# A change to a kernel

A Trainium2 kernel in raw Bass. Each change is traced through the code before it is run; then its result is given, and at the end why.

## The inputs

From the reference program:

~~~python
D_MODEL = 1024
BATCH = 1
SEQ = 1024
DEPTH = 1
CONV_WIDTH = 3
D_CONV = D_MODEL
CONV_GROUPS = 16
RET_HEADS = 4
RET_QK_DIM = D_MODEL // RET_HEADS
RET_V_DIM = 2 * D_MODEL // RET_HEADS
D_RET_QK = RET_HEADS * RET_QK_DIM
D_RET_V = RET_HEADS * RET_V_DIM
CHUNK = 128
ROPE_BASE = 10000.0
EPS = 1e-6
SPLITS = (D_CONV, D_CONV, D_CONV, D_CONV, D_RET_QK, D_RET_QK, D_RET_V, D_RET_V, D_MODEL, D_MODEL)
D_IN = sum(SPLITS)
kernel_name = "hybrid_shortconv_retention_gated_merge"
_drawn_inputs = setup_inputs
def setup_inputs(seed: int = 0) -> dict:
    key = jax.random.key(seed)
    ks = jax.random.split(key, 10)
    f32 = jnp.float32
    x = jax.random.normal(ks[0], (BATCH, SEQ, D_MODEL), f32)
    norm_g = 1.0 + 0.01 * jax.random.normal(ks[1], (DEPTH, D_MODEL), f32)
    w_in = jax.random.normal(ks[2], (DEPTH, D_MODEL, D_IN), f32) * D_MODEL ** -0.5
    conv_w = jax.random.normal(ks[3], (DEPTH, CONV_WIDTH, D_CONV), f32) * CONV_WIDTH ** -0.5
    conv_b = 0.01 * jax.random.normal(ks[4], (DEPTH, D_CONV), f32)
    w_a_out = jax.random.normal(ks[5], (DEPTH, D_CONV, D_MODEL), f32) * D_CONV ** -0.5
    w_b_out = jax.random.normal(ks[6], (DEPTH, D_RET_V, D_MODEL), f32) * D_RET_V ** -0.5
    w_o = jax.random.normal(ks[7], (DEPTH, D_MODEL, D_MODEL), f32) * D_MODEL ** -0.5
    final_g = 1.0 + 0.01 * jax.random.normal(ks[8], (D_MODEL,), f32)
    return {"x": x, "norm_g": norm_g, "w_in": w_in, "conv_w": conv_w, "conv_b": conv_b,
            "w_a_out": w_a_out, "w_b_out": w_b_out, "w_o": w_o, "final_g": final_g}
def setup_inputs(seed=0):
    import zlib
    import numpy as np
    out = dict(_drawn_inputs(seed))
    spreads = {}
    factors = {'norm_g': 6.154, 'conv_b': 200.0, 'final_g': 200.0, 'w_b_out': 8.0}
    for name, (base, spread) in spreads.items():
        noise = np.random.default_rng([zlib.crc32(name.encode()), seed]).standard_normal(out[name].shape)
        drawn = base * np.exp(spread * noise) if base else spread * noise
        out[name] = __import__('jax').numpy.asarray(drawn.astype(out[name].dtype))
    for name, factor in factors.items():
        out[name] = (out[name] * factor).astype(out[name].dtype)
    return out
~~~

## The kernel

This version passes the check below. Parts that the changes do not touch are left out, as marked.

~~~python
from contextlib import ExitStack
import numpy as np
import concourse.bass as bass
from concourse import mybir
F32 = mybir.dt.float32
F32R = mybir.dt.float32r
BF16 = mybir.dt.bfloat16
ACT = mybir.ActivationFunctionType
ALU = mybir.AluOpType
P = 128
D = 1024
T = 1024
KT = D // P
TT = T // P
BANK = 512
BANKS = 8
BLOCK = 1024
HEADS = 4
QK = D // HEADS
DQ = QK // P
V = 2 * D // HEADS
ET = V // P
CHUNK = P
EPS = 1e-6
HALF = T // 2
# ... lines 26 to 55 stand in the diff
    freq = (10000.0 ** (-(np.arange(0, QK, 2, dtype=np.float32) / np.float32(QK)).astype(np.float64)))
# ... lines 57 to 69 left out
    return rope, table.astype(np.float32), np.eye(P, dtype=np.float32)
# ... lines 71 to 77 stand in the diff
        return stack.enter_context(nc.sbuf_tensor(name, shape, dt))
    def sem(name):
        return held.enter_context(nc.semaphore(name))
    w_hi = sb(held, "w_hi", [P, RING, BLOCK], F32R)
    w_lo = sb(held, "w_lo", [P, RING, BLOCK], F32R)
    w_raw = sb(held, "w_raw", [P, RAW, BLOCK], F32)
    ident = sb(held, "ident", [P, P], F32)
# ... lines 85 to 88 left out
    rms_var, rms_scale, minus_half = (small[:, n * TT:(n + 1) * TT] for n in range(3))
    square_sum = small[:, 3 * TT:4 * TT]
    eps = small[:, 4 * TT:4 * TT + 1]
# ... lines 92 to 109 stand in the diff
            with ExitStack() as s2:
                u_pad = sb(s2, "u_pad", [P, T + CONV - 1], F32)
# ... lines 112 to 116 left out
        with ExitStack() as s:
# ... lines 118 to 123 left out
            state_hi = sb(s, "state_hi", [P, 2, DQ * V], F32R)
            state_lo = sb(s, "state_lo", [P, 2, DQ * V], F32R)
# ... lines 126 to 129 left out
            with ExitStack() as s2:
                rope_sb = sb(s2, "rope_sb", [P, 2, T], F32)
                turn_1 = sb(s2, "turn_1", [P, T], F32)
# ... lines 133 to 153 stand in the diff
        table[:, 0:P], table[:, P:P + 1], table[:, P + 1:P + 2], table[:, P + 2:P + 3], table[:, P + 3:P + 4])
    raw_in = [sem(f"raw_in{n}") for n in range(RAW)]
    hi_ready = sem("hi_ready")
    parts_ready = sem("parts_ready")
    block_done = sem("block_done")
# ... lines 159 to 178 stand in the diff
    mixed_out = sem("mixed_out")
    rope_in = sem("rope_in")
    turn_step = sem("turn_step")
# ... lines 182 to 188 stand in the diff
    state_ready = sem("state_ready")
    o_square_ready = sem("o_square_ready")
    o_var_ready = sem("o_var_ready")
# ... lines 192 to 197 stand in the diff
    merged_ready = sem("merged_ready")
# ... lines 199 to 202 left out
    last_square_ready = sem("last_square_ready")
    last_var_ready = sem("last_var_ready")
    last_scale_ready = sem("last_scale_ready")
    result_ready = sem("result_ready")
    result_out = sem("result_out")
    CONV_STEPS, TURN_STEPS = 5, 6
    OUT_TILES = HALF // P
    def pair(j):
        return psum[:, 2 * j:2 * j + 2, :].rearrange("p b n -> p (b n)")
    block = held.enter_context(nc.Block())
    @block.sync
    def _(sp):
        def load_block(b, offset):
# ... lines 216 to 246 stand in the diff
        with sp.Fori(0, KT // 2) as i:
# ... lines 248 to 251 left out
                    sp.dma_start(mixed_a_d[2 * i + j // 2], mixed_a[:, j // 2, :]).then_inc(mixed_out, 16)
# ... lines 253 to 282 stand in the diff
# ... lines 283 to 290 left out
            with sp.Fori(0, YB_BLOCKS // RING - 1) as i:
                for j in range(RING):
# ... lines 293 to 298 stand in the diff
                sp.wait_ge(result_out, 16 * OUT_TILES)
            sp.dma_start(result[:, :, :], x_rows[half * OUT_TILES:(half + 1) * OUT_TILES].rearrange("t p n -> p t n"))\
                .then_inc(result_in, 16)
            for k in range(OUT_BLOCKS):
                if first + YB_BLOCKS + k + RAW + 2 < STREAM:
                    load_block(0, first + YB_BLOCKS + k)
# ... lines 305 to 313 stand in the diff
        pool.memset(ones[:, :], 1.0).then_inc(pool_consts, 1)
# ... lines 315 to 326 stand in the diff
            pool.wait_ge(o_square_ready, TT * h + (n + 1))
# ... lines 328 to 330 left out
# ... lines 331 to 354 stand in the diff
            n = offset
# ... lines 356 to 387 stand in the diff
            act.wait_ge(conv_step, CONV_STEPS * c + 3)
            nc.scalar.activation(u_pad[:, CONV - 1:], pair(0), ACT.Copy).then_inc(pair_read[0], 1)
            split_hi(4 * c, CONV_0 + 3)
            split_hi(4 * c, CONV_0 + 4)
            act.wait_ge(block_done, 4 * c + (RING + CONV_0 + 3))
            act.wait_ge(conv_step, CONV_STEPS * c + 4)
            nc.scalar.activation(gate_zb[:, :], pair(2), ACT.Sigmoid).then_inc(sig_c_ready, 1)
# ... lines 395 to 421 left out
        with act.Fori(0, HEADS) as h:
            for j in range(4):
                split_hi(HEAD_BLOCKS * h, HEAD_0 + j + 2)
                if j % 2:
                    for d, part in enumerate((turn_1, turn_2)):
                        dst = (q_hi, k_hi)[j // 2]
                        act.wait_ge(turn_step, 2 * TURN_STEPS * h + (TURN_STEPS * (1 + j // 2) + (3, 5)[d]))
                        nc.scalar.activation(dst[:, d, :], part[:, :], ACT.Copy).then_inc(turn_hi_ready, 1)
            for s in range(4):
                split_hi(HEAD_BLOCKS * h, HEAD_0 + 4 + s + 2)
            for t in range(TT):
                if t < BANKS - 1:
                    act.wait_ge(bank_full[t], full_head(t, h, 0))
                else:
                    act.wait_ge(block_done, HEAD_BLOCKS * h + (RING + HEAD_0 + HEAD_BLOCKS))
# ... lines 437 to 460 stand in the diff
            nc.scalar.activation(o_hi[:, e % RING, :], o_raw[:, e % RING, :], ACT.Copy).then_inc(o_hi_ready, 1)
        split_o_hi(0, 0)
        split_o_hi(0, 1)
        for half in range(2):
# ... lines 465 to 474 left out
            for k in range(KT):
                act.wait_ge(merged_ready, half * KT + k + 1)
                if half and k == 0:
                    act.wait_ge(block_done, RING + LAST_0 + HALF_BLOCKS)
                nc.scalar.activation(m_hi[:, k, :], merged[:, k, :], ACT.Copy).then_inc(m_hi_ready, 1)
                if first + YB_BLOCKS + k + 2 < STREAM:
                    split_hi(0, first + YB_BLOCKS + k + 2)
                if half == 0 and k >= OUT_BLOCKS - 2:
                    split_o_hi(0, YB_BLOCKS + k - (OUT_BLOCKS - 2))
            for t in range(OUT_TILES):
                act.wait_ge(pair_read[t], last_read(t, half, 3))
                if half or t:
                    act.wait_ge(last_square_ready, half * OUT_TILES + t)
                nc.scalar.activation(unused_last[:, :], result[:, t, :], ACT.Square,
                                     accum_out=square_sum[:, t % 2:t % 2 + 1]).then_inc(last_square_ready, 1)
    @block.vector
    def _(dve):
        def split_lo(b, offset):
            n = offset
# ... lines 494 to 530 stand in the diff
# ... lines 531 to 535 left out
            dve.wait_ge(pair_read[0], c + (READ_CONV + 1))
            dve.wait_ge(block_done, 4 * c + (RING + CONV_0 + 2))
# ... lines 538 to 598 left out
        def score(h, n):
# ... lines 600 to 609 left out
            nc.vector.tensor_tensor(score_lo[:, n % 2, :], at[:, 0:P], score_hi[:, n % 2, :].bitcast(F32),
                                    ALU.subtract).then_inc(pair_read[0], 1)
        def new_state(h, n):
            for b in (2, 3):
                dve.wait_ge(bank_full[b], full_head(b, h, 1 + n))
            if n == 0:
                made = nc.vector.tensor_copy(state[:, :], pair(1))
            else:
# ... lines 618 to 631 stand in the diff
# ... lines 632 to 640 left out
# ... lines 641 to 666 stand in the diff
                split_lo(0, first + j + 2)
            dve.wait_ge(gates_back, 32 * (half + 1))
            n0 = half * KT
            def gated(k):
                if k < BANKS - 1:
                    dve.wait_ge(bank_full[k], full_last(k, half, 0))
# ... lines 673 to 691 left out
            for k in range(1, KT):
                add_mixed(k)
                if first + YB_BLOCKS + k + 1 < STREAM:
                    split_lo(0, first + YB_BLOCKS + k + 1)
# ... lines 696 to 701 stand in the diff
            dve.wait_ge(final_in, 16)
            def add_x(t):
                dve.wait_ge(bank_full[2 * t], full_last(2 * t, half, 1))
                if t < OUT_TILES - 1:
                    dve.wait_ge(bank_full[2 * t + 1], full_last(2 * t + 1, half, 1))
# ... lines 707 to 720 left out
    def _(pe):
        def product(dst, left, right, start, stop, l=slice(None), r=slice(None)):
            (l_hi, l_lo), (r_hi, r_lo) = left, right
# ... lines 724 to 736 stand in the diff
                    last = product(psum[:, 2 * j + part, :], (w_hi[:, slot, w], w_lo[:, slot, w]),
                                   (hi[:, k, t], lo[:, k, t]), k == 0, k == KT - 1)
            last.then_inc(block_done, 1)
        def row_blocks(b, n, read):
            for s in range(4):
                pe.wait_ge(parts_ready, b + (n + s + 1))
                slot = (n + s) % RING
                for kk in range(2):
                    k = 2 * s + kk
                    for t in range(TT):
                        if k == 0 and t % 2 == 0:
                            pe.wait_ge(pair_read[t // 2], read(t // 2))
                        rows, c = slice(t * P, (t + 1) * P), slice(kk * V, (kk + 1) * V)
                        last = product(psum[:, t, :], (h_hi[:, k, rows], h_lo[:, k, rows]),
                                       (w_hi[:, slot, c], w_lo[:, slot, c]), k == 0, k == KT - 1)
                        if k == KT - 1 and t < BANKS - 1:
# ... lines 753 to 781 stand in the diff
            return slice(n * P, (n + 1) * P)
        def scores(h, n):
            bank = n % 2
            pe.wait_ge(pair_read[0], head_read(0, h, 3 + max(n - 1, 0)))
# ... lines 786 to 801 left out
        def rows(h, n):
# ... lines 803 to 807 left out
            if n:
                pe.wait_ge(state_ready, (TT - 1) * h + n)
                for d in range(DQ):
                    c = slice(d * V, (d + 1) * V)
                    last = product(psum[:, bank, :], (q_hi[:, d, chunk(n)], q_lo[:, d, chunk(n)]),
                                   (state_hi[:, (n - 1) % 2, c], state_lo[:, (n - 1) % 2, c]), False, d == DQ - 1)
# ... lines 814 to 820 stand in the diff
            last.then_inc(bank_full[bank], 1)
        pe.wait_ge(ident_ready, 1)
        with pe.Fori(0, HEADS) as h:
            for j in range(4):
                channel_block(HEAD_BLOCKS * h, HEAD_0 + j, j, head_read(j, h, 0), h_hi, h_lo)
            row_blocks(HEAD_BLOCKS * h, HEAD_0 + 4, lambda j: head_read(j, h, 1))
# ... lines 827 to 832 stand in the diff
            for n in range(TT):
# ... lines 834 to 836 left out
                if n + 1 < TT - 1:
# ... lines 838 to 844 stand in the diff
            pe.wait_ge(o_ready, 4 * i + (half * YB_BLOCKS + e + 1))
# ... lines 846 to 855 left out
        for half in range(2):
# ... lines 857 to 880 left out
def weight_stream(w_in, w_a, w_b, w_o):
    def channels(w, c0):
        return w[:, c0:c0 + P].reshape(KT, P, P).transpose(1, 0, 2).reshape(P, BLOCK)
    def columns(w, c0):
        return [w[2 * s * P:(2 * s + 2) * P, c0:c0 + V].reshape(2, P, V).transpose(1, 0, 2).reshape(P, BLOCK)
                for s in range(4)]
# ... lines 887 to 894 stand in the diff
        blocks += [channels(w_in, ga0 + d * P), channels(w_a, d * P)]
# ... lines 896 to 901 stand in the diff
# ... lines 902 to 904 left out
    rope, table, identity = constants()
# ... lines 906 to 909 left out
        "columns": np.ascontiguousarray(np.concatenate([a.reshape(KT, P).T for a in per_tile], axis=1)),
# ... lines 911 to 923 left out
~~~

## The check

Each version is built for the chip and then run in the instruction-level simulator with its race detector on. The run must end, and the outputs must be finite and agree with the reference within bounds. A version can fail by a data race, a semaphore race, a deadlock, NaN or inf, wrong values, a read of memory that it has not written, or a refusal by the build. The simulator fills memory that was never written with NaN and refuses most reads of bytes that still belong to an earlier tile.

## Change 1, to the kernel above

~~~diff
--- before.py
+++ after.py
@@ -26,30 +26,34 @@
 CONV = 3
 RING = 4
 RAW = 2
-GB_BLOCKS, SILU_BLOCKS, CONV_BLOCKS, MIX_BLOCKS = KT, 4 * HEADS, 4 * KT, 2 * KT
-HEAD_BLOCKS, YB_BLOCKS, OUT_BLOCKS = 8, HEADS * ET, KT
-SILU_0 = GB_BLOCKS
-CONV_0 = SILU_0 + SILU_BLOCKS
+X_RING = 4
+GB_BLOCKS, CONV_BLOCKS, MIX_BLOCKS = KT, 4 * KT, 2 * KT
+HEAD_BLOCKS, YB_BLOCKS, OUT_BLOCKS = 8 + ET, HEADS * ET, KT
+SILU_0 = 8
+CONV_0 = GB_BLOCKS
 MIX_0 = CONV_0 + CONV_BLOCKS
 HEAD_0 = MIX_0 + MIX_BLOCKS
 LAST_0 = HEAD_0 + HEADS * HEAD_BLOCKS
 HALF_BLOCKS = YB_BLOCKS + OUT_BLOCKS
 STREAM = LAST_0 + 2 * HALF_BLOCKS
 READ_GB = 1
-READ_SILU = READ_GB + GB_BLOCKS // 4
-READ_CONV = READ_SILU + 2 * HEADS
+READ_CONV = READ_GB + GB_BLOCKS // 4
 READ_MIX = READ_CONV + KT
 READ_HEAD = READ_MIX + MIX_BLOCKS // 4
 RET_READS = [TT, TT - 1, TT, TT]
+HEAD_READS = [n + 4 for n in RET_READS]
+SILU_PAIR = [3, 0, 1, 2]
 def head_read(j, h, n):
-    return (3 + RET_READS[j]) * h + (READ_HEAD + n)
+    return HEAD_READS[j] * h + (READ_HEAD + n)
 def ret_read(j, h, n):
-    return head_read(j, h, 3 + n + 1)
+    return head_read(j, h, (4 if j == 3 else 3) + n + 1)
+def silu_reads(m):
+    return 4 if m == 0 else HEAD_READS[SILU_PAIR[m]]
 def last_read(j, half, n):
-    return READ_HEAD + HEADS * (3 + RET_READS[j]) + 3 * half + n
+    return READ_HEAD + HEADS * HEAD_READS[j] + 3 * half + n
 def full_head(bank, h, n):
     uses = [4, 4, TT - 1, TT - 1, 4, 4, 4, 4][bank]
-    return uses * h + n if bank == 7 else (1 + uses) * h + (HEADS + n + 1)
+    return uses * h + n if bank == 7 else (1 + uses) * h + (n + 1)
 def full_last(bank, half, n):
     return full_head(bank, HEADS, 0) + 2 * half + n
 def constants():
@@ -71,7 +75,7 @@
 def build(nc, x_t, x_rows, columns, weights, final_g, rope, head_table, identity, out):
     gate_b_d = nc.dram_tensor("gate_b_scratch", (KT, P, T), F32, kind="Internal").ap()
     mixed_a_d = nc.dram_tensor("mixed_a_scratch", (KT, P, T), F32, kind="Internal").ap()
-    silu_d = nc.dram_tensor("silu_scratch", (HEADS, TT, P, V), F32, kind="Internal").ap()
+    silu_d = nc.dram_tensor("silu_scratch", (HEADS * ET, P, T), F32, kind="Internal").ap()
     o_d = nc.dram_tensor("o_scratch", (2, HEADS * ET, P, HALF), F32, kind="Internal").ap()
     held = ExitStack()
     def sb(stack, name, shape, dt):
@@ -92,18 +96,19 @@
     psum = held.enter_context(nc.psum_tensor("psum", [P, BANKS, BANK], F32))
     def g_col(k):
         return cols[:, k:k + 1]
+    with ExitStack() as s:
+        rows_raw = sb(s, "rows_raw", [P, TT, D], F32)
+        diagonal = sb(s, "diagonal", [P, TT, P], F32)
+        ones = sb(s, "ones", [P, P], F32)
     with ExitStack() as upper:
         h_hi = sb(upper, "h_hi", [P, KT, T], F32R)
         h_lo = sb(upper, "h_lo", [P, KT, T], F32R)
         with ExitStack() as s:
-            x_raw = sb(s, "x_raw", [P, KT, T], F32)
-            squares = sb(s, "squares", [P, KT, T], F32)
-            ones = sb(s, "ones", [P, P], F32)
-            diagonal = sb(s, "diagonal", [P, TT, P], F32)
-        with ExitStack() as s:
+            xg_hi = sb(s, "xg_hi", [P, KT, T], F32R)
+            xg_lo = sb(s, "xg_lo", [P, KT, T], F32R)
+            x_raw = sb(s, "x_raw", [P, X_RING, T], F32)
             gate_b = sb(s, "gate_b", [P, 4, T], F32)
-            sig_z = sb(s, "sig_z", [P, TT, V], F32)
-            silu_z = sb(s, "silu_z", [P, TT, V], F32)
+            factors = sb(s, "factors", [P, T], F32)
         with ExitStack() as s:
             y_hi = sb(s, "y_hi", [P, KT, T], F32R)
             y_lo = sb(s, "y_lo", [P, KT, T], F32R)
@@ -133,21 +138,22 @@
                 turn_2 = sb(s2, "turn_2", [P, T], F32)
             with ExitStack() as s2:
                 state = sb(s2, "state", [P, DQ * V], F32)
-                silu_in = sb(s2, "silu_in", [P, 2, V], F32)
                 o_t = sb(s2, "o_t", [P, 2, ET, P], F32)
                 o_rows = sb(s2, "o_rows", [P, V], F32)
                 table = sb(s2, "table", [P, P + 4], F32)
                 unused = sb(s2, "unused", [P, V], BF16)
+                silu_z = sb(s2, "silu_z", [P, T], F32)
     with ExitStack() as last:
-        o_raw = sb(last, "o_raw", [P, RING, HALF], F32)
-        o_hi = sb(last, "o_hi", [P, RING, HALF], F32R)
-        o_lo = sb(last, "o_lo", [P, RING, HALF], F32R)
         m_hi = sb(last, "m_hi", [P, KT, HALF], F32R)
         m_lo = sb(last, "m_lo", [P, KT, HALF], F32R)
         merged = sb(last, "merged", [P, KT, HALF], F32)
+        result = sb(last, "result", [P, 4, D], F32)
+        o_raw = sb(last, "o_raw", [P, RING, HALF], F32)
+        silu_raw = sb(last, "silu_raw", [P, RING, HALF], F32)
+        o_hi = sb(last, "o_hi", [P, RING, HALF], F32R)
+        o_lo = sb(last, "o_lo", [P, RING, HALF], F32R)
         gate_b_in = sb(last, "gate_b_in", [P, KT, HALF], F32)
         mixed_in = sb(last, "mixed_in", [P, KT, HALF], F32)
-        result = sb(last, "result", [P, 4, D], F32)
         final_sb = sb(last, "final_sb", [P, D], F32)
         unused_last = sb(last, "unused_last", [P, D], BF16)
     decay, key_decay, xi_mean, xi, chunk_decay = (
@@ -159,20 +165,23 @@
     bank_full = [sem(f"bank_full{b}") for b in range(BANKS)]
     pair_read = [sem(f"pair_read{j}") for j in range(BANKS // 2)]
     consts_in = sem("consts_in")
-    x_in = [sem(f"x_in{k}") for k in range(KT)]
+    ident_in = sem("ident_in")
+    x_in = [sem(f"x_in{n}") for n in range(X_RING)]
+    rows_in = [sem(f"rows_in{t}") for t in range(TT)]
     pool_consts = sem("pool_consts")
     ident_ready = sem("ident_ready")
+    xg_hi_ready = sem("xg_hi_ready")
+    xg_ready = sem("xg_ready")
     squares_ready = sem("squares_ready")
-    sums_full = sem("sums_full")
+    var_ready = sem("var_ready")
     rms_ready = sem("rms_ready")
     diag_ready = sem("diag_ready")
-    rms_full = sem("rms_full")
+    factors_full = sem("factors_full")
     h_scaled = sem("h_scaled")
     h_hi_ready = sem("h_hi_ready")
-    h_ready = sem("h_ready")
+    h_ready = [sem(f"h_ready{n}") for n in range(2)]
+    gate_b_ready = sem("gate_b_ready")
     gate_b_out = sem("gate_b_out")
-    sig_z_ready = sem("sig_z_ready")
-    silu_out = sem("silu_out")
     sig_c_ready = sem("sig_c_ready")
     conv_step = sem("conv_step")
     y_ready = sem("y_ready")
@@ -182,7 +191,8 @@
     turn_hi_ready = sem("turn_hi_ready")
     v_hi_ready = sem("v_hi_ready")
     table_in = sem("table_in")
-    silu_back = [sem(f"silu_back{n}") for n in range(2)]
+    sig_z_ready = sem("sig_z_ready")
+    silu_out = sem("silu_out")
     score_made = sem("score_made")
     score_hi_ready = sem("score_hi_ready")
     state_hi_ready = sem("state_hi_ready")
@@ -192,6 +202,8 @@
     o_scale_ready = sem("o_scale_ready")
     o_out = [sem(f"o_out{n}") for n in range(2)]
     o_back = [sem(f"o_back{n}") for n in range(RING)]
+    silu_back = [sem(f"silu_back{n}") for n in range(RING)]
+    o_gated = sem("o_gated")
     o_hi_ready = sem("o_hi_ready")
     o_ready = sem("o_ready")
     gates_back = sem("gates_back")
@@ -216,31 +228,45 @@
             n = offset + RAW + 2
             sp.wait_ge(parts_ready, b + (n - RAW + 1))
             sp.dma_start(w_raw[:, n % RAW, :], weights[b + n]).then_inc(raw_in[n % RAW], 16)
-        sp.sem_inc(gate_b_out, 4 * 16)
-        sp.sem_inc(silu_out, TT * 16)
+        sp.sem_inc(silu_out, 16)
         sp.sem_inc(mixed_out, 2 * 16)
         for n in range(2):
             sp.sem_inc(o_out[n], 16)
-        sp.dma_start(x_raw[:, 0, :], x_t[0]).then_inc(x_in[0], 16)
-        sp.dma_start(ident[:, :], identity).then_inc(consts_in, 16)
+        def load_x(n):
+            sp.dma_start(x_raw[:, n % X_RING, :], x_t[n % KT]).then_inc(x_in[n % X_RING], 16)
+        def load_rows(t):
+            sp.dma_start(rows_raw[:, t, :], x_rows[t]).then_inc(rows_in[t], 16)
+        load_x(0)
         sp.dma_start(cols[:, :], columns).then_inc(consts_in, 16)
-        for k in range(1, KT):
-            sp.dma_start(x_raw[:, k, :], x_t[k]).then_inc(x_in[k], 16)
-        for n in range(RAW):
-            sp.dma_start(w_raw[:, n, :], weights[n]).then_inc(raw_in[n], 16)
-        for n in range(2):
-            load_block(0, n - 2)
-        with sp.Fori(0, GB_BLOCKS // 4) as i:
-            for j in range(4):
-                load_block(4 * i, j)
-                sp.wait_ge(pair_read[j], i + (READ_GB + 1))
-                sp.dma_start(gate_b_d[4 * i + j], gate_b[:, j, :]).then_inc(gate_b_out, 16)
-        with sp.Fori(0, HEADS) as g:
-            for s in range(4):
-                load_block(4 * g, SILU_0 + s)
-            for t in range(TT):
-                sp.wait_ge(pair_read[t // 2], 2 * g + (READ_SILU + t % 2 + 1))
-                sp.dma_start(silu_d[g, t], silu_z[:, t, :]).then_inc(silu_out, 16)
+        sp.dma_start(w_raw[:, 0, :], weights[0]).then_inc(raw_in[0], 16)
+        for k in range(1, X_RING):
+            load_x(k)
+        for k in range(X_RING, KT):
+            sp.wait_ge(xg_ready, k - X_RING + 1)
+            load_x(k)
+        sp.dma_start(w_raw[:, 1, :], weights[1]).then_inc(raw_in[1], 16)
+        sp.dma_start(ident[:, :], identity).then_inc(ident_in, 16)
+        for t in range(TT // 2):
+            load_rows(t)
+        load_block(0, -2)
+        for t in range(TT // 2, TT):
+            load_rows(t)
+        load_block(0, -1)
+        for k in range(X_RING):
+            sp.wait_ge(xg_ready, k + X_RING + 1)
+            load_x(KT + k)
+        load_block(0, 0)
+        for k in range(X_RING, KT):
+            sp.wait_ge(h_ready[k % 2], (k - X_RING) // 2 + 1)
+            load_x(KT + k)
+        for b in range(GB_BLOCKS):
+            if b:
+                load_block(0, b)
+            if b < 4:
+                sp.wait_ge(gate_b_ready, b + 1)
+            else:
+                sp.wait_ge(pair_read[b - 4], READ_GB + 2)
+            sp.dma_start(gate_b_d[b], gate_b[:, b % 4, :]).then_inc(gate_b_out, 16)
         with sp.Fori(0, KT) as c:
             for j in range(4):
                 load_block(4 * c, CONV_0 + j)
@@ -253,30 +279,41 @@
         with sp.Fori(0, HEADS) as h:
             for n in range(2):
                 sp.wait_ge(o_out[n], 64 * h + 16)
+            sp.wait_ge(silu_out, 64 * h + 16)
             sp.wait_ge(mixed_out, (2 + KT) * 16)
             sp.dma_start(rope_sb[:, :, :], rope.rearrange("c p t -> p c t")).then_inc(rope_in, 16)
-            for j in range(HEAD_BLOCKS):
+            def store_silu(m):
+                j = SILU_PAIR[m]
+                sp.wait_ge(pair_read[j], head_read(j, h, silu_reads(m)))
+                sp.dma_start(silu_d[ET * h + m], silu_z[:, :]).then_inc(silu_out, 16)
+            def store_o(n):
+                sp.wait_ge(pair_read[3], ret_read(3, h, n))
+                at = (n % 4) * P
+                sp.dma_start(o_d[n // 4].rearrange("(h e) p c -> h p e c", e=ET)[h, :, :, at:at + P],
+                             o_t[:, n % 2, :, :]).then_inc(o_out[n % 2], 16)
+            for j in range(SILU_0):
                 load_block(HEAD_BLOCKS * h, HEAD_0 + j)
                 if j == 5:
                     sp.wait_ge(turn_step, 2 * TURN_STEPS * h + 3 * TURN_STEPS)
                     sp.wait_ge(turn_hi_ready, 4 * h + 4)
                     sp.dma_start(table[:, :], head_table[h]).then_inc(table_in, 16)
-                    for n in range(2):
-                        sp.dma_start(silu_in[:, n, :], silu_d[h, n]).then_inc(silu_back[n], 16)
-            for n in range(TT):
-                if n + 2 < TT:
-                    sp.wait_ge(pair_read[2], ret_read(2, h, n))
-                    sp.dma_start(silu_in[:, n % 2, :], silu_d[h, n + 2]).then_inc(silu_back[n % 2], 16)
-                sp.wait_ge(pair_read[3], ret_read(3, h, n))
-                at = (n % 4) * P
-                sp.dma_start(o_d[n // 4].rearrange("(h e) p c -> h p e c", e=ET)[h, :, :, at:at + P],
-                             o_t[:, n % 2, :, :]).then_inc(o_out[n % 2], 16)
+            load_block(HEAD_BLOCKS * h, HEAD_0 + SILU_0)
+            store_silu(0)
+            for n in range(TT - 1):
+                store_o(n)
+            load_block(HEAD_BLOCKS * h, HEAD_0 + SILU_0 + 1)
+            store_silu(1)
+            store_o(TT - 1)
+            for m in range(2, ET):
+                load_block(HEAD_BLOCKS * h, HEAD_0 + SILU_0 + m)
+                store_silu(m)
         def load_o(half, e):
             sp.dma_start(o_raw[:, e % RING, :], o_d[half, e]).then_inc(o_back[e % RING], 16)
+            sp.dma_start(silu_raw[:, e % RING, :], silu_d[e, :, half * HALF:(half + 1) * HALF])\
+                .then_inc(silu_back[e % RING], 16)
         for n in range(2):
             sp.wait_ge(o_out[n], 64 * HEADS + 16)
-        for e in range(RING):
-            load_o(0, e)
+        sp.wait_ge(silu_out, 64 * HEADS + 16)
         for half in range(2):
             first = LAST_0 + half * HALF_BLOCKS
             at = half * HALF
@@ -293,6 +330,8 @@
                     load_block(4 * i, first + j)
                     sp.wait_ge(o_ready, 4 * i + (half * YB_BLOCKS + j + 1))
                     sp.dma_start(o_raw[:, j, :], o_d[half, 4 * i + (j + RING)]).then_inc(o_back[j], 16)
+                    sp.dma_start(silu_raw[:, j, :], silu_d[4 * i + (j + RING), :, at:at + HALF])\
+                        .then_inc(silu_back[j], 16)
             for j in range(RING):
                 load_block(0, first + YB_BLOCKS - RING + j)
             if half:
@@ -305,9 +344,9 @@
                 if half == 0 and k < RING:
                     sp.wait_ge(o_ready, YB_BLOCKS - RING + k + 1)
                     load_o(1, k)
-            for t in range(OUT_TILES):
-                sp.wait_ge(result_ready, half * OUT_TILES + t + 1)
-                sp.dma_start(out[half * OUT_TILES + t], result[:, t, :]).then_inc(result_out, 16)
+        for t in range(OUT_TILES):
+            sp.wait_ge(result_ready, OUT_TILES + t + 1)
+            sp.dma_start(out[OUT_TILES + t], result[:, t, :]).then_inc(result_out, 16)
         sp.wait_ge(result_out, 2 * OUT_TILES * 16)
     @block.gpsimd
     def _(pool):
@@ -315,12 +354,12 @@
         pool.memset(minus_half, -0.5).then_inc(pool_consts, 1)
         pool.memset(eps, EPS).then_inc(pool_consts, 1)
         pool.wait_ge(pool_consts, 3)
-        pool.wait_ge(pair_read[2], READ_GB)
+        pool.wait_ge(var_ready, 1)
         nc.gpsimd.tensor_tensor(rms_scale, rms_var, minus_half, ALU.pow).then_inc(rms_ready, 1)
-        for k in range(KT):
+        for k in range(1, KT, 2):
             pool.wait_ge(h_hi_ready, k + 1)
-            nc.gpsimd.tensor_tensor(h_lo[:, k, :], x_raw[:, k, :], h_hi[:, k, :].bitcast(F32), ALU.subtract)\
-                .then_inc(h_ready, 1)
+            nc.gpsimd.tensor_tensor(h_lo[:, k, :], x_raw[:, k % X_RING, :], h_hi[:, k, :].bitcast(F32), ALU.subtract)\
+                .then_inc(h_ready[1], 1)
         def o_factor(h, n):
             v = rms_var[:, n % 2:n % 2 + 1]
             r = rms_scale[:, n % 2:n % 2 + 1]
@@ -331,24 +370,30 @@
             nc.gpsimd.tensor_tensor(r, v, minus_half[:, 0:1], ALU.pow).then_inc(o_var_ready, 1)
             pool.wait_ge(o_var_ready, 2 * TT * h + (2 * n + 2))
             nc.gpsimd.tensor_tensor(r, r, xi, ALU.mult).then_inc(o_scale_ready, 1)
-        def state_low(h, n):
-            pool.wait_ge(state_hi_ready, (TT - 1) * h + (n + 1))
-            nc.gpsimd.tensor_tensor(state_lo[:, n % 2, :], state[:, :], state_hi[:, n % 2, :].bitcast(F32),
-                                    ALU.subtract).then_inc(state_ready, 1)
         with pool.Fori(0, HEADS) as h:
             pool.wait_ge(table_in, 16 * h + 16)
-            state_low(h, 0)
             for n in range(TT):
                 o_factor(h, n)
-                if n + 1 < TT - 1:
-                    state_low(h, n + 1)
+        pool.wait_ge(pair_read[3], ret_read(3, HEADS - 1, TT - 1))
+        for n in range(2):
+            pool.wait_ge(o_out[n], 64 + 16)
+        pool.wait_ge(silu_out, 64 + 16)
+        for e in range(RING):
+            pool.dma_start(o_raw[:, e, :], o_d[0, e]).then_inc(o_back[e], 16)
+            pool.dma_start(silu_raw[:, e, :], silu_d[e, :, 0:HALF]).then_inc(silu_back[e], 16)
         for t in range(2 * OUT_TILES):
+            if t == OUT_TILES:
+                pool.wait_ge(result_ready, t)
+                pool.dma_start(out[t - 1], result[:, t - 1, :]).then_inc(result_out, 16)
             v, r = rms_var[:, t % 2:t % 2 + 1], rms_scale[:, t % 2:t % 2 + 1]
             pool.wait_ge(last_square_ready, t + 1)
             nc.gpsimd.tensor_scalar(v, square_sum[:, t % 2:t % 2 + 1], 1.0 / D, EPS, ALU.mult, ALU.add)\
                 .then_inc(last_var_ready, 1)
             pool.wait_ge(last_var_ready, t + 1)
             nc.gpsimd.tensor_tensor(r, v, minus_half[:, 0:1], ALU.pow).then_inc(last_scale_ready, 1)
+            if 1 <= t < OUT_TILES:
+                pool.wait_ge(result_ready, t)
+                pool.dma_start(out[t - 1], result[:, t - 1, :]).then_inc(result_out, 16)
     @block.scalar
     def _(act):
         def split_hi(b, offset):
@@ -356,32 +401,41 @@
             act.wait_ge(raw_in[n % RAW], 8 * b + 16 * (n // RAW + 1))
             act.wait_ge(block_done, b + (n + 1))
             nc.scalar.activation(w_hi[:, n % RING, :], w_raw[:, n % RAW, :], ACT.Copy).then_inc(hi_ready, 1)
+        act.wait_ge(consts_in, 16)
         for k in range(KT):
-            act.wait_ge(x_in[k], 16)
-            nc.scalar.activation(squares[:, k, :], x_raw[:, k, :], ACT.Square).then_inc(squares_ready, 1)
-        act.wait_ge(consts_in, 32)
+            act.wait_ge(x_in[k % X_RING], 16 * (k // X_RING + 1))
+            nc.scalar.activation(xg_hi[:, k, :], x_raw[:, k % X_RING, :], ACT.Copy, scale=g_col(k))\
+                .then_inc(xg_hi_ready, 1)
+            if k == 0:
+                split_hi(0, 0)
+        split_hi(0, 1)
+        act.wait_ge(ident_in, 16)
         nc.scalar.activation(ident_r[:, :], ident[:, :], ACT.Copy).then_inc(ident_ready, 1)
-        split_hi(0, 0)
-        split_hi(0, 1)
+        for t in range(TT):
+            act.wait_ge(rows_in[t], 16)
+            nc.scalar.activation(rows_raw[:, t, :], rows_raw[:, t, :], ACT.Square,
+                                 accum_out=square_sum[:, t:t + 1]).then_inc(squares_ready, 1)
+            if t == TT // 2:
+                split_hi(0, 2)
+        split_hi(0, 3)
+        def scaled_gate(j):
+            act.wait_ge(pair_read[j], READ_GB + 1)
+            nc.scalar.activation(gate_b[:, j, :], gate_b[:, j, :], ACT.Sigmoid).then_inc(gate_b_ready, 1)
         for k in range(KT):
+            if k == 2:
+                split_hi(0, 4)
+                scaled_gate(0)
             act.wait_ge(h_scaled, k + 1)
-            nc.scalar.activation(h_hi[:, k, :], x_raw[:, k, :], ACT.Copy).then_inc(h_hi_ready, 1)
-        act.wait_ge(h_ready, KT)
-        with act.Fori(0, GB_BLOCKS // 4) as i:
-            for j in range(4):
-                split_hi(4 * i, j + 2)
-                act.wait_ge(block_done, 4 * i + (RING + j + 1))
-                act.wait_ge(gate_b_out, 64 * i + 64)
-                nc.scalar.activation(gate_b[:, j, :], pair(j), ACT.Sigmoid).then_inc(pair_read[j], 1)
-        with act.Fori(0, HEADS) as g:
-            for s in range(4):
-                split_hi(4 * g, SILU_0 + s + 2)
-            for t in range(TT):
-                if t < BANKS - 1:
-                    act.wait_ge(bank_full[t], g + 1)
-                else:
-                    act.wait_ge(block_done, 4 * g + (RING + SILU_0 + 4))
-                nc.scalar.activation(sig_z[:, t, :], psum[:, t, :], ACT.Sigmoid).then_inc(sig_z_ready, 1)
+            nc.scalar.activation(h_hi[:, k, :], x_raw[:, k % X_RING, :], ACT.Copy).then_inc(h_hi_ready, 1)
+        split_hi(0, 5)
+        for j in range(1, 4):
+            scaled_gate(j)
+        for j in range(4):
+            split_hi(0, 4 + j + 2)
+            act.wait_ge(block_done, RING + 4 + j + 1)
+            act.wait_ge(gate_b_out, 64)
+            nc.scalar.activation(gate_b[:, j, :], pair(j), ACT.Sigmoid).then_inc(pair_read[j], 1)
+        act.wait_ge(gate_b_out, 16 * KT)
         with act.Fori(0, KT) as c:
             split_hi(4 * c, CONV_0 + 2)
             act.wait_ge(block_done, 4 * c + (RING + CONV_0 + 1))
@@ -437,24 +491,36 @@
                 nc.scalar.activation(v_hi[:, t, :], psum[:, t, :], ACT.Copy).then_inc(v_hi_ready, 1)
             score_parts(h, 0)
             score_parts(h, 1)
+            act.wait_ge(table_in, 16 * h + 16)
+            def silu_sigmoid(m):
+                split_hi(HEAD_BLOCKS * h, HEAD_0 + SILU_0 + m + 2)
+                act.wait_ge(block_done, HEAD_BLOCKS * h + (RING + HEAD_0 + SILU_0 + m + 1))
+                act.wait_ge(silu_out, 64 * h + (16 * m + 16))
+                nc.scalar.activation(silu_z[:, :], pair(SILU_PAIR[m]), ACT.Sigmoid).then_inc(sig_z_ready, 1)
+            silu_sigmoid(0)
             state_parts(h, 0)
-            act.wait_ge(table_in, 16 * h + 16)
             for n in range(TT):
                 if n + 2 < TT:
                     score_parts(h, n + 2)
+                o_bank = psum[:, 4 + n % 2, :]
                 act.wait_ge(bank_full[4 + n % 2], full_head(4, h, 1 + n // 2))
                 if n:
                     act.wait_ge(o_square_ready, TT * h + n)
-                nc.scalar.activation(unused[:, :], psum[:, 4 + n % 2, :], ACT.Square,
-                                     scale=xi_mean, accum_out=square_sum[:, n % 2:n % 2 + 1])\
-                    .then_inc(o_square_ready, 1)
+                nc.scalar.activation(unused[:, :], o_bank, ACT.Square, scale=xi_mean,
+                                     accum_out=square_sum[:, n % 2:n % 2 + 1]).then_inc(o_square_ready, 1)
                 if n + 1 < TT - 1:
                     state_parts(h, n + 1)
                 if n:
                     o_back_copy(h, n - 1)
+                act.wait_ge(o_scale_ready, TT * h + (n + 1))
+                nc.scalar.activation(o_rows[:, :], o_bank, ACT.Copy, scale=rms_scale[:, n % 2:n % 2 + 1])\
+                    .then_inc(pair_read[2], 1)
+            silu_sigmoid(1)
             o_back_copy(h, TT - 1)
+            for m in range(2, ET):
+                silu_sigmoid(m)
         def split_o_hi(i, e):
-            act.wait_ge(o_back[e % RING], 16 * i + 16 * (e // RING + 1))
+            act.wait_ge(o_gated, 4 * i + (e + 1))
             if e >= RING:
                 half, tile = divmod(e - RING, YB_BLOCKS)
                 act.wait_ge(block_done, 4 * i + (RING + LAST_0 + half * HALF_BLOCKS + tile + 1))
@@ -494,37 +560,53 @@
             dve.wait_ge(hi_ready, b + (n + 1))
             nc.vector.tensor_tensor(w_lo[:, n % RING, :], w_raw[:, n % RAW, :], w_hi[:, n % RING, :].bitcast(F32),
                                     ALU.subtract).then_inc(parts_ready, 1)
-        for j in (0, 1, 3):
+        for j in range(3):
             dve.sem_inc(pair_read[j], 1)
         dve.sem_inc(conv_step, CONV_STEPS)
         dve.sem_inc(turn_step, TURN_STEPS)
-        split_lo(0, 0)
+        dve.wait_ge(consts_in, 16)
+        for k in range(KT):
+            dve.wait_ge(xg_hi_ready, k + 1)
+            nc.vector.scalar_tensor_tensor(xg_lo[:, k, :], x_raw[:, k % X_RING, :], g_col(k),
+                                           xg_hi[:, k, :].bitcast(F32), ALU.mult, ALU.subtract)\
+                .then_inc(xg_ready, 1)
+            if k == 0:
+                split_lo(0, 0)
         split_lo(0, 1)
-        dve.wait_ge(sums_full, 1)
-        nc.vector.tensor_scalar(rms_var, psum[:, 5, 0:TT], 1.0 / D, EPS, ALU.mult, ALU.add)\
-            .then_inc(pair_read[2], 1)
+        split_lo(0, 2)
+        dve.wait_ge(squares_ready, TT)
+        nc.vector.tensor_scalar(rms_var, square_sum, 1.0 / D, EPS, ALU.mult, ALU.add).then_inc(var_ready, 1)
+        split_lo(0, 3)
         dve.wait_ge(rms_ready, 1)
-        dve.wait_ge(consts_in, 32)
+        dve.wait_ge(ident_in, 16)
         for t in range(TT):
             nc.vector.tensor_scalar(diagonal[:, t, :], ident[:, :], rms_scale[:, t:t + 1], None, ALU.mult)\
                 .then_inc(diag_ready, 1)
-        dve.wait_ge(rms_full, 2)
+        dve.wait_ge(factors_full, 2)
+        nc.vector.tensor_copy(factors[:, :], pair(3)).then_inc(pair_read[3], 1)
+        def scaled_gate(j):
+            dve.wait_ge(block_done, RING + j + 1)
+            nc.vector.tensor_tensor(gate_b[:, j, :], pair(j), factors[:, :], ALU.mult).then_inc(pair_read[j], 1)
+        def h_low(k):
+            dve.wait_ge(h_hi_ready, k + 1)
+            nc.vector.tensor_tensor(h_lo[:, k, :], x_raw[:, k % X_RING, :], h_hi[:, k, :].bitcast(F32), ALU.subtract)\
+                .then_inc(h_ready[0], 1)
+        dve.wait_ge(pair_read[3], READ_GB)
         for k in range(KT):
-            nc.vector.scalar_tensor_tensor(x_raw[:, k, :], x_raw[:, k, :], g_col(k), pair(3),
+            dve.wait_ge(x_in[k % X_RING], 32 + 16 * (k // X_RING + 1))
+            nc.vector.scalar_tensor_tensor(x_raw[:, k % X_RING, :], x_raw[:, k % X_RING, :], g_col(k), factors[:, :],
                                            ALU.mult, ALU.mult).then_inc(h_scaled, 1)
-        with dve.Fori(0, GB_BLOCKS // 4) as i:
-            for j in range(4):
-                split_lo(4 * i, j + 2)
-        with dve.Fori(0, HEADS) as g:
-            for s in range(4):
-                split_lo(4 * g, SILU_0 + s + 2)
-            dve.wait_ge(silu_out, TT * 16 * g + TT * 16)
-            for t in range(TT):
-                dve.wait_ge(sig_z_ready, TT * g + (t + 1))
-                nc.vector.tensor_tensor(silu_z[:, t, :], psum[:, t, :], sig_z[:, t, :], ALU.mult)\
-                    .then_inc(pair_read[t // 2], 1)
-        dve.wait_ge(gate_b_out, 64 + 16 * KT)
-        dve.wait_ge(silu_out, TT * 16 * (HEADS + 1))
+            if k == 1:
+                scaled_gate(0)
+                split_lo(0, 4)
+            if k % 2:
+                h_low(k - 1)
+        split_lo(0, 5)
+        for j in range(1, 4):
+            scaled_gate(j)
+        for j in range(4):
+            split_lo(0, 4 + j + 2)
+        dve.wait_ge(gate_b_out, 16 * KT)
         nc.vector.memset(u_pad[:, 0:CONV - 1], 0.0)
         with dve.Fori(0, KT) as c:
             def step(n):
@@ -618,14 +700,10 @@
                 dve.wait_ge(state_ready, (TT - 1) * h + n)
                 made = nc.vector.scalar_tensor_tensor(state[:, :], state[:, :], chunk_decay, pair(1), ALU.mult, ALU.add)
             made.then_inc(pair_read[1], 1)
-        def gated_rows(h, n):
-            dve.wait_ge(o_scale_ready, TT * h + (n + 1))
-            dve.wait_ge(silu_back[n % 2], 64 * h + 16 * (n // 2 + 1))
-            if n:
-                dve.wait_ge(bank_full[6 + (n - 1) % 2], full_head(6 + (n - 1) % 2, h, 1 + (n - 1) // 2))
-            nc.vector.scalar_tensor_tensor(o_rows[:, :], psum[:, 4 + n % 2, :], rms_scale[:, n % 2:n % 2 + 1],
-                                           silu_in[:, n % 2, :], ALU.mult, ALU.mult)\
-                .then_inc(pair_read[2], 1)
+        def state_low(h, n):
+            dve.wait_ge(state_hi_ready, (TT - 1) * h + (n + 1))
+            nc.vector.tensor_tensor(state_lo[:, n % 2, :], state[:, :], state_hi[:, n % 2, :].bitcast(F32),
+                                    ALU.subtract).then_inc(state_ready, 1)
         with dve.Fori(0, HEADS) as h:
             for j in range(4):
                 split_lo(HEAD_BLOCKS * h, HEAD_0 + j + 2)
@@ -641,26 +719,44 @@
             dve.wait_ge(table_in, 16 * h + 16)
             score(h, 0)
             score(h, 1)
+            def silu_product(m):
+                j = SILU_PAIR[m]
+                split_lo(HEAD_BLOCKS * h, HEAD_0 + SILU_0 + m + 2)
+                dve.wait_ge(sig_z_ready, ET * h + (m + 1))
+                nc.vector.tensor_tensor(silu_z[:, :], pair(j), silu_z[:, :], ALU.mult).then_inc(pair_read[j], 1)
+            silu_product(0)
             new_state(h, 0)
+            state_low(h, 0)
             for n in range(TT):
                 if n + 2 < TT:
                     score(h, n + 2)
                 if n + 1 < TT - 1:
                     new_state(h, n + 1)
-                gated_rows(h, n)
+                    state_low(h, n + 1)
+            for m in range(1, ET):
+                silu_product(m)
         def split_o_lo(i, e):
             dve.wait_ge(o_hi_ready, 4 * i + (e + 1))
             nc.vector.tensor_tensor(o_lo[:, e % RING, :], o_raw[:, e % RING, :], o_hi[:, e % RING, :].bitcast(F32),
                                     ALU.subtract).then_inc(o_ready, 1)
+        def gate_o(i, e):
+            n = e % RING
+            for back in (o_back[n], silu_back[n]):
+                dve.wait_ge(back, 16 * i + 16 * (e // RING + 1))
+            nc.vector.tensor_tensor(o_raw[:, n, :], o_raw[:, n, :], silu_raw[:, n, :], ALU.mult).then_inc(o_gated, 1)
+        gate_o(0, 0)
+        gate_o(0, 1)
         split_o_lo(0, 0)
         split_o_lo(0, 1)
         for half in range(2):
             first, e0 = LAST_0 + half * HALF_BLOCKS, half * YB_BLOCKS
             for j in range(2):
+                gate_o(0, e0 + j + 2)
                 split_lo(0, first + j + 2)
                 split_o_lo(0, e0 + j + 2)
             with dve.Fori(0, YB_BLOCKS // RING - 1) as i:
                 for j in range(2, 2 + RING):
+                    gate_o(i, e0 + j + 2)
                     split_lo(4 * i, first + j + 2)
                     split_o_lo(i, e0 + j + 2)
             for j in range(YB_BLOCKS - 2, YB_BLOCKS):
@@ -696,6 +792,8 @@
                 merged_lo(k)
             if half == 0:
                 split_lo(0, first + YB_BLOCKS + OUT_BLOCKS + 1)
+                gate_o(0, YB_BLOCKS)
+                gate_o(0, YB_BLOCKS + 1)
                 split_o_lo(0, YB_BLOCKS)
                 split_o_lo(0, YB_BLOCKS + 1)
             dve.wait_ge(result_in, 16 * (half + 1))
@@ -724,13 +822,13 @@
             nc.tensor.matmul(dst, l_hi, r_hi, start=start, stop=False)
             nc.tensor.matmul(dst, l_hi, r_lo, start=False, stop=False)
             return nc.tensor.matmul(dst, l_lo, r_hi, start=False, stop=stop)
-        def channel_block(b, n, j, read, hi, lo, arriving=False):
+        def channel_block(b, n, j, read, hi, lo, arrived=None):
             pe.wait_ge(parts_ready, b + (n + 1))
             pe.wait_ge(pair_read[j], read)
             slot = n % RING
             for k in range(KT):
-                if arriving:
-                    pe.wait_ge(h_ready, k + 1)
+                if arrived:
+                    pe.wait_ge(*arrived(k))
                 w = slice(k * P, (k + 1) * P)
                 for part in range(2):
                     t = slice(part * BANK, (part + 1) * BANK)
@@ -753,29 +851,25 @@
                             last.then_inc(bank_full[t], 1)
                 last.then_inc(block_done, 1)
         pe.sem_inc(block_done, RING)
-        pe.wait_ge(pool_consts, 2)
-        for k in range(KT):
-            pe.wait_ge(squares_ready, k + 1)
-            for t in range(TT):
-                last = nc.tensor.matmul(psum[:, 5, t:t + 1], squares[:, k, t * P:(t + 1) * P], ones[:, 0:1],
-                                        start=(k == 0 and t == 0), stop=(k == KT - 1), skip_group_check=True)
-        last.then_inc(sums_full, 1)
-        for part in range(2):
-            pe.wait_ge(diag_ready, (part + 1) * TT // 2)
-            nc.tensor.matmul(psum[:, 6 + part, :], ones[:, :],
-                             diagonal[:, part * TT // 2:(part + 1) * TT // 2, :].rearrange("p t n -> p (t n)"),
-                             start=True, stop=True).then_inc(rms_full, 1)
-        with pe.Fori(0, GB_BLOCKS // 4) as i:
-            for j in range(4):
-                channel_block(4 * i, j, j, i + READ_GB, h_hi, h_lo, arriving=j == 0)
-        with pe.Fori(0, HEADS) as g:
-            row_blocks(4 * g, SILU_0, lambda j: 2 * g + READ_SILU)
+        for j in range(4):
+            channel_block(0, j, j, READ_GB, xg_hi, xg_lo, (lambda k: (xg_ready, k + 1)) if j == 0 else None)
+            if j == 2:
+                pe.wait_ge(pool_consts, 3)
+                for part in range(2):
+                    pe.wait_ge(diag_ready, (part + 1) * TT // 2)
+                    nc.tensor.matmul(psum[:, 6 + part, :], ones[:, :],
+                                     diagonal[:, part * TT // 2:(part + 1) * TT // 2, :].rearrange("p t n -> p (t n)"),
+                                     start=True, stop=True).then_inc(factors_full, 1)
+        for j in range(4):
+            channel_block(0, 4 + j, j, READ_GB + 1, h_hi, h_lo,
+                          (lambda k: (h_ready[k % 2], k // 2 + 1)) if j == 0 else None)
         with pe.Fori(0, KT) as c:
             for j in range(4):
                 channel_block(4 * c, CONV_0 + j, j, c + READ_CONV, h_hi, h_lo)
-        pe.wait_ge(y_ready, KT)
         with pe.Fori(0, KT // 2) as i:
             for j in range(4):
+                if j == 1:
+                    pe.wait_ge(y_ready, KT)
                 hi, lo = (y_hi, y_lo) if j % 2 else (h_hi, h_lo)
                 channel_block(4 * i, MIX_0 + j, j, i + READ_MIX, hi, lo)
         def chunk(n):
@@ -814,7 +908,7 @@
             last.then_inc(bank_full[bank], 1)
         def transposed(h, n):
             bank = 6 + n % 2
-            pe.wait_ge(pair_read[3], head_read(3, h, 3 + max(n - 1, 0)))
+            pe.wait_ge(pair_read[3], head_read(3, h, 4 + max(n - 1, 0)))
             pe.wait_ge(pair_read[2], ret_read(2, h, n))
             for e in range(ET):
                 last = nc.tensor.transpose(psum[:, bank, e * P:(e + 1) * P], o_rows[:, e * P:(e + 1) * P], ident[:, :])
@@ -827,6 +921,10 @@
             pe.wait_ge(turn_step, 2 * TURN_STEPS * h + 3 * TURN_STEPS)
             scores(h, 0)
             scores(h, 1)
+            def silu_block(m):
+                j = SILU_PAIR[m]
+                channel_block(HEAD_BLOCKS * h, HEAD_0 + SILU_0 + m, j, head_read(j, h, silu_reads(m) - 1), h_hi, h_lo)
+            silu_block(0)
             for j in range(BANKS // 2):
                 pe.wait_ge(pair_read[j], head_read(j, h, 3))
             update(h, 0)
@@ -838,7 +936,10 @@
                     update(h, n + 1)
                 if n:
                     transposed(h, n - 1)
+            silu_block(1)
             transposed(h, TT - 1)
+            silu_block(2)
+            silu_block(3)
         def o_block(i, half, e, start, stop):
             n = LAST_0 + half * HALF_BLOCKS + e
             pe.wait_ge(parts_ready, 4 * i + (n + 1))
@@ -887,8 +988,6 @@
     b0, c0, x0, z0, q0, k0 = (n * D for n in range(6))
     v0, zb0, ga0, gb0 = 6 * D, 8 * D, 10 * D, 11 * D
     blocks = [channels(w_in, gb0 + d * P) for d in range(KT)]
-    for h in range(HEADS):
-        blocks += columns(w_in, zb0 + h * V)
     for c in range(KT):
         blocks += [channels(w_in, at + c * P) for at in (c0, x0, z0, b0)]
     for d in range(KT):
@@ -896,6 +995,7 @@
     for h in range(HEADS):
         blocks += [channels(w_in, at + h * QK + d * P) for at in (q0, k0) for d in range(DQ)]
         blocks += columns(w_in, v0 + h * V)
+        blocks += [channels(w_in, zb0 + h * V + e * P) for e in range(ET)]
     ends = [w_b[e * P:(e + 1) * P] for e in range(YB_BLOCKS)] + [w_o[k * P:(k + 1) * P] for k in range(OUT_BLOCKS)]
     return np.ascontiguousarray(np.stack(blocks + ends + ends))
 def kernel(x, norm_g, w_in, conv_w, conv_b, w_a_out, w_b_out, w_o, final_g):
~~~

### Trace

1. Hunks in order.
 - Constants: silu blocks move into the heads (`HEAD_BLOCKS = 8 + ET` = 12, `CONV_0` = 8); read counts change, `HEAD_READS` = [12, 11, 12, 12]; `full_head` drops `HEADS`.
 - `silu_d` is reshaped to channel tiles.
 - Buffers: `rows_raw`, `diagonal` and `ones` alias `h_hi`/`h_lo`; `xg_hi/lo`, a 4-slot `x_raw` and `factors` are new; `silu_in` gives way to `silu_z`; `last` is reordered with `silu_raw`.
 - Semaphores: `xg_*`, `factors_full`, split `h_ready`, `silu_back`, `o_gated`.
 - SP: new prologue, silu stores, o and silu reloads.
 - Pool: odd `h_lo`, no `state_low`, first o loads, early result stores.
 - ACT: prologue, `silu_sigmoid`, `o_rows` copy; `split_o_hi` now waits on `o_gated`.
 - DVE: prologue, `state_low`, `silu_product`, `gate_o`.
 - PE: first four blocks on `xg`, silu channel blocks, `y_ready` wait moved.
 - Host: weight order.

2. Space in the prologue. Named held tiles: 16384+16384+8192+512, plus `ident_r` 512, and the small columns. Upper is 65536; the stage is 65536+16384+16384+4096 = 102400. The visible sum is near 210,000 bytes against about 208 KiB usable by the Trainium skill's SBUF page. A few hundred bytes of column tables fit; their exact lines are left out.

3. Does `h_hi` overwrite `rows_raw` early? `h_hi` waits `h_scaled`, which follows `factors_full` 2, which follows `diag_ready`, `rms_ready`, `var_ready` and `squares_ready` 8. The PE reads of `ones` and `diagonal` end with `factors_full`. `h_lo[:, 1]`, over `ones`, waits `h_hi_ready` 2. The order is carried through.

4. Does the prologue stall? `x_in` slots reach 32 in the first pass; the second pass waits 48 for k=0 and 64 for k=4. The load of k=4 waits `h_ready[0]` 1, supplied by `h_low(0)` at DVE k=1; k=5 waits Pool's `h_ready[1]` 1; k=7 waits 2, from Pool k=3. Before `h_low(0)`, DVE runs `split_lo(0, 4)`, needing `hi_ready` 5. ACT gives that at k=2 before waiting `h_scaled` 3, and raw block 4 was queued by `load_block(0, 0)` once parts reached 3. Block 3 on PE waits `pair_read[3]` = 1, given by the `factors` copy, since `range(3)` no longer seeds pair 3. `gate_b_out` reaches 64 after stores 0 to 3, whose block loads need parts up to 6, made by `split_lo(0, 5)`. At the end pair counts are 3 = `READ_CONV`. No cycle.

5. Head counts. Pair 3: three early reads, silu as the fourth, then eight transposes: 12. Pair 0: 3+8+1; pair 1: 3+7+1; pair 2: 3+8+1. `transposed` n=0 waits 4, so the silu product has read banks 6 and 7; n=2 waits 5, so bank 6's n=0 is read. `silu_block(1)` waits 11 on pair 0, after all eight scores. `silu_z` is overwritten at m=1 only after `silu_out` 64h+32, which is store 0. Head splits reach offsets 2 to 9 before silu, then 10 to 13, of which 12 and 13 are the next head's 0 and 1. These agree.

6. Does `o_rows` get overwritten while PE transposes it, now that DVE's bank wait is gone? ACT runs `o_back_copy(h, n - 1)` first; it consumes that transpose's bank, though its body is left out. State: `new_state` waits `state_ready`, now incremented by DVE's own `state_low` after `state_hi_ready`; ACT's part n+1 follows the square on `rows(n)`, the last reader of that state slot.

7. Pool's `o_out[n]` ≥ 80 looks short of the final 272. It loads only `o_d[0, 0..3]`, which are head 0's tiles, and SP itself waits 80 before head 1's stores. 80 therefore means head 0 has landed. The last `pair_read[3]` wait follows all PE uses of the retention operands beneath `o_raw`.

8. `gate_o` counts in half 0: tiles 0 and 1 before, 2 and 3 at j=0,1, then three trips of four, tiles 4 to 15. `o_gated` = 16 when the Fori ends. First trip: tile 4 needs SP's i=0, j=0 load, which needs the split of `first + 2` and `o_ready` 1, both already made at DVE j=0. Last trip, tile 15 likewise needs the split of `first + 13` and tile 11's parts. The loop itself moves.

9. Now the half-0 tail, where tiles 16 and 17 are prepared. ACT, in the merge loop:
 `act.wait_ge(merged_ready, half * KT + k + 1)`, then the copy to `m_hi[:, k, :]`, then `split_hi`, then
 `if half == 0 and k >= OUT_BLOCKS - 2: split_o_hi(0, YB_BLOCKS + k - (OUT_BLOCKS - 2))`.
 With `OUT_BLOCKS` = 8, trip k=6 calls `split_o_hi(0, 16)`. That now begins `act.wait_ge(o_gated, 4 * i + (e + 1))`: `o_gated` ≥ 17. Formerly it waited `o_back`, met by a DMA alone.

10. Who supplies the seventeenth gate? DVE: `for k in range(1, KT):` does `add_mixed(k)`, `split_lo(0, first + YB_BLOCKS + k + 1)`, then `merged_lo(k)` at the same indentation. Only after that loop, at `if half == 0:`, come `split_lo(...)`, `gate_o(0, YB_BLOCKS)` and `gate_o(0, YB_BLOCKS + 1)`. So `gate_o(0, 16)` follows `merged_lo(7)`.

11. Can `merged_lo(7)` finish while ACT sits in trip 6? Its body is left out, but `m_lo` is the residue of `merged` against `m_hi`, as every printed split is, and `m_hi_ready` is the count ACT raises for it. Its tile 7 comes from ACT's trip k=7, behind trip 6's `split_o_hi(0, 16)` on the same engine. The Trainium skill's PSUM page says the ScalarE and VectorE queues are strict FIFO, so neither later instruction can pass the waiting one.

12. Could something else raise `o_gated`? Its only increment is in `gate_o`, called by DVE alone. Is the cycle reached? DVE's k=7 `split_lo(first + 24)` needs only ACT's trip-6 `split_hi(first + 24)`, ahead of the stuck wait, so DVE gets as far as `merged_lo(7)`. ACT waits for 17 with 16 present; DVE waits for `m_hi[7]`. The cycle is closed.

13. Forecast: earlier aliases and counts hold on the printed lines. The half-0 tail should stop on every schedule, ACT in `split_o_hi(0, 16)` and DVE in `merged_lo(7)`, before final outputs complete. The remaining doubt is the unseen body of `merged_lo`.

Verdict before the run: it deadlocks (chance of passing: 4 in 100).

### Result

The version deadlocked.

~~~text
DeadlockException: Deadlock detected!
simulate(): machine quiescent with 45 timeline(s) still parked — deadlock:
  core 0 I-1231: parked on SemWait { wait: SyncWait { sync_type: semaphore, id: 104, ant_name: Some("block_done"), wait_mode: sem_ge_reg, wait_value: None, wait_reg: Some("Activation_tmp_1228") }, receive_overhead_ns: 8 }
  core 0 I-2070: parked on SemWait { wait: SyncWait { sync_type: semaphore, id: 153, ant_name: Some("v_hi_ready"), wait_mode: sem_ge_reg, wait_value: None, wait_reg: Some("DVE_tmp_2067") }, receive_overhead_ns: 7 }
  core 0 I-3895: parked on SemWait { wait: SyncWait { sync_type: semaphore, id: 116, ant_name: Some("pair_read3"), wait_mode: sem_ge_reg, wait_value: None, wait_reg: Some("PE_tmp_3866") }, receive_overhead_ns: 29 }
[cut]
~~~

## Trying a fix

The message, cut after three entries, parks ACT on `block_done`, DVE on `v_hi_ready` and PE on `pair_read3`. ACT's bank-7 read of V still waits `RING + HEAD_0 + HEAD_BLOCKS`. Change 1's `HEAD_BLOCKS = 8 + ET` turns that end-of-V count into end-of-head: in head 0, 72 instead of 68. PE has finished eight blocks and `scores`; `silu_block(0)` waits `head_read(3, h, 3)`, likely including DVE's bank-7 V read, which needs ACT's eighth `v_hi_ready`. The three waits form a cycle. The wait must count `SILU_0` = 8 blocks; moving the silu blocks would undo the aim. Steps 9 to 12 name a later cycle: `split_o_hi(0, 16)` needs a gate issued after `merged_lo(7)`. Its gates therefore move into the DVE merge trips.

~~~diff
--- before.py
+++ after.py
@@ -488,5 +488,5 @@
                     act.wait_ge(bank_full[t], full_head(t, h, 0))
                 else:
-                    act.wait_ge(block_done, HEAD_BLOCKS * h + (RING + HEAD_0 + HEAD_BLOCKS))
+                    act.wait_ge(block_done, HEAD_BLOCKS * h + (RING + HEAD_0 + SILU_0))
                 nc.scalar.activation(v_hi[:, t, :], psum[:, t, :], ACT.Copy).then_inc(v_hi_ready, 1)
             score_parts(h, 0)
@@ -791,8 +791,8 @@
                     split_lo(0, first + YB_BLOCKS + k + 1)
                 merged_lo(k)
+                if half == 0 and k >= OUT_BLOCKS - 2:
+                    gate_o(0, YB_BLOCKS + k - (OUT_BLOCKS - 2))
             if half == 0:
                 split_lo(0, first + YB_BLOCKS + OUT_BLOCKS + 1)
-                gate_o(0, YB_BLOCKS)
-                gate_o(0, YB_BLOCKS + 1)
                 split_o_lo(0, YB_BLOCKS)
                 split_o_lo(0, YB_BLOCKS + 1)
~~~

Count 68 is reached when V's last block ends, before PE waits for pair 3, so ACT can release DVE and PE. In the tail, gate 16 follows `merged_lo(6)` and gate 17 follows `merged_lo(7)`; ACT writes each matching `m_hi` before it waits. Their loads depend on parts already split by k=2. No space or total count changes. The remaining risk is a fault in the rest of the heads or the ending, which the first run never reached. Chance of passing: 77 in 100.

The patched version stopped with an error in the simulator.

~~~text
RuntimeError: Attempt to update semaphore #166 o_back0 but it's being used by a software dma
~~~

### A second try, on top of the first

The first stop no longer shows; the message is now semaphore ownership, a fault the deadlock hid. It says that `o_back0` is updated while "being used by a software dma". Pool's `pool.dma_start(o_raw[:, e, :], o_d[0, e])` raises `o_back[e]`; a DMA from Pool is a software one by the Trainium skill's DMA page. SP's loop later raises the same `o_back[j]` from a hardware queue. Change 1 set this off by giving the first four loads to Pool. `silu_back` mixes the two in the same way, and so does `result_out`, with half 0 stored partly before SP stores half 1. Pool's DMAs need semaphores of their own, with the waits recounted; returning the loads to SP would undo the change.

~~~diff
--- before.py
+++ after.py
@@ -204,4 +204,6 @@
     o_back = [sem(f"o_back{n}") for n in range(RING)]
     silu_back = [sem(f"silu_back{n}") for n in range(RING)]
+    first_back = [sem(f"first_back{n}") for n in range(RING)]
+    early_out = sem("early_out")
     o_gated = sem("o_gated")
     o_hi_ready = sem("o_hi_ready")
@@ -336,5 +338,5 @@
                 load_block(0, first + YB_BLOCKS - RING + j)
             if half:
-                sp.wait_ge(result_out, 16 * OUT_TILES)
+                sp.wait_ge(early_out, 16 * OUT_TILES)
             sp.dma_start(result[:, :, :], x_rows[half * OUT_TILES:(half + 1) * OUT_TILES].rearrange("t p n -> p t n"))\
                 .then_inc(result_in, 16)
@@ -348,5 +350,5 @@
             sp.wait_ge(result_ready, OUT_TILES + t + 1)
             sp.dma_start(out[OUT_TILES + t], result[:, t, :]).then_inc(result_out, 16)
-        sp.wait_ge(result_out, 2 * OUT_TILES * 16)
+        sp.wait_ge(result_out, OUT_TILES * 16)
     @block.gpsimd
     def _(pool):
@@ -380,10 +382,10 @@
         pool.wait_ge(silu_out, 64 + 16)
         for e in range(RING):
-            pool.dma_start(o_raw[:, e, :], o_d[0, e]).then_inc(o_back[e], 16)
-            pool.dma_start(silu_raw[:, e, :], silu_d[e, :, 0:HALF]).then_inc(silu_back[e], 16)
+            pool.dma_start(o_raw[:, e, :], o_d[0, e]).then_inc(first_back[e], 16)
+            pool.dma_start(silu_raw[:, e, :], silu_d[e, :, 0:HALF]).then_inc(first_back[e], 16)
         for t in range(2 * OUT_TILES):
             if t == OUT_TILES:
                 pool.wait_ge(result_ready, t)
-                pool.dma_start(out[t - 1], result[:, t - 1, :]).then_inc(result_out, 16)
+                pool.dma_start(out[t - 1], result[:, t - 1, :]).then_inc(early_out, 16)
             v, r = rms_var[:, t % 2:t % 2 + 1], rms_scale[:, t % 2:t % 2 + 1]
             pool.wait_ge(last_square_ready, t + 1)
@@ -394,5 +396,5 @@
             if 1 <= t < OUT_TILES:
                 pool.wait_ge(result_ready, t)
-                pool.dma_start(out[t - 1], result[:, t - 1, :]).then_inc(result_out, 16)
+                pool.dma_start(out[t - 1], result[:, t - 1, :]).then_inc(early_out, 16)
     @block.scalar
     def _(act):
@@ -742,6 +744,9 @@
         def gate_o(i, e):
             n = e % RING
-            for back in (o_back[n], silu_back[n]):
-                dve.wait_ge(back, 16 * i + 16 * (e // RING + 1))
+            if e < RING:
+                dve.wait_ge(first_back[n], 32)
+            else:
+                for back in (o_back[n], silu_back[n]):
+                    dve.wait_ge(back, 16 * i + 16 * (e // RING))
             nc.vector.tensor_tensor(o_raw[:, n, :], o_raw[:, n, :], silu_raw[:, n, :], ALU.mult).then_inc(o_gated, 1)
         gate_o(0, 0)
~~~

Each DMA semaphore now has one kind of issuer. A first tile waits for both loads, 32; tile 4 waits SP's first 16, and tile 16 waits 64, after three loop loads and `load_o(1, 0)`. Half 0 gives `early_out` 64 before SP reloads `result`; half 1 gives `result_out` 64. Five semaphores are added, and the numbers seen leave room below 256. A race in the ending, or a left-out wait on `result_out`, remains possible. Chance of passing: 80 in 100.

The patched version passed the check.

The passing run confirms both count and semaphore repairs and shows no further fault; the patched version was not run on a chip. They cure the faults and keep Pool's early transfers, at the price of five semaphores. The tail hunk, resting on the left-out body of `merged_lo`, was never tested alone. The first stop's link from `pair_read3` through DVE's bank-7 V read also rests on left-out lines. "half 0 stored partly" is false: Pool stores all four tiles. Loads returned to SP would undo only that part.

## Why change 1 failed

The deciding rule comes from the code: a count wait must be met by increments not behind it. `HEAD_BLOCKS` = 8 protected the V wait before the change, being exactly the end of the V blocks. A chip would hang too, since each of the three engines waits for an increment that comes only after another's wait.

The second fault has its rule from the simulator's refusal: a semaphore in use by a software DMA takes no update from another kind of issuer. Before the change SP issued the o loads and the result stores, so their semaphores were not mixed.

The trace in hindsight. Deadlock came, but by another cause than the one forecast: steps 9 to 12 chose the half-0 tail, which that run never reached. No step recounted the `v_hi` wait that `HEAD_BLOCKS` raises, and steps 7 and 8 checked the o loads' order and counts without asking who raises `o_back`.

Step 12, "DVE gets as far as `merged_lo(7)`", is false: DVE is parked in the heads. Step 13, "earlier aliases and counts hold on the printed lines", is false: ACT's V count is out of reach. Step 13's stop, "ACT in `split_o_hi(0, 16)`", is false: ACT is parked on `block_done`.

The tail cycle is plausible but unproven, and rests on the left-out body of `merged_lo`: the patched version moved the gates. Steps 2 and 6 also used left-out lines.

To carry over. When a change enlarges a block-count constant by appending blocks to a loop body, recount every untouched wait that used the old constant to mean "the end of the earlier blocks". When it hands some of a stream's DMAs to Pool, give those DMAs semaphores that SP's DMAs do not raise, and recount the waits.
